# A change to a kernel

A Trainium2 kernel in Tile for eight cores. Each change is traced through the code before it is run; then its result is given, and at the end why.

## The inputs

From the reference program:

~~~python
D_MODEL = 1024
BATCH = 1
SEQ = 256
DEPTH = 2
GRID_W = 64
CTX_LEN = 256
N_EVEN = (DEPTH + 1) // 2
N_ODD = DEPTH // 2
N_MOD = 9
DEEPNORM_ALPHA = (2.0 * DEPTH) ** 0.25
DEEPNORM_BETA = (8.0 * DEPTH) ** -0.25
LN_EPS = 1e-5
RMS_EPS = 1e-6
MACARON_WEIGHT = 0.5
FFN_HIDDEN = ((8 * D_MODEL // 3 + 255) // 256) * 256
HYENA_WIDTH = D_MODEL // 2
HYENA_ORDER = 2
HYENA_FILTERS = HYENA_ORDER - 1
HYENA_PROJ = (HYENA_ORDER + 1) * HYENA_WIDTH
HYENA_BANDS = 16
HYENA_EMB = 1 + 2 * HYENA_BANDS
HYENA_FILTER_HIDDEN = 64
HYENA_FAST_DECAY = 0.3
HYENA_SLOW_DECAY = 1.5
HYENA_TARGET = 1e-2
GLA_WIDTH = D_MODEL - HYENA_WIDTH
GLA_HEADS = 4
GLA_DV = GLA_WIDTH // GLA_HEADS
GLA_DK = GLA_DV // 2
GLA_QK = GLA_HEADS * GLA_DK
GLA_RANK = 16
GLA_TAU = 16.0
GLA_CHUNK = 64
EVEN_SIZES = (HYENA_PROJ, GLA_QK, GLA_QK, GLA_WIDTH, GLA_WIDTH, GLA_RANK, GLA_RANK)
EVEN_IN = HYENA_PROJ + 2 * GLA_QK + 2 * GLA_WIDTH + 2 * GLA_RANK
ATTN_HEAD_DIM = 128
ATTN_KV_HEADS = 2
~~~

The reference program's inputs, by name, type and shape, before any split over the cores:

~~~text
x: bfloat16 [1, 256, 1024]
c: bfloat16 [1, 1024]
ctx: bfloat16 [1, 256, 1024]
c_ctx: bfloat16 [1024]
ada_w: bfloat16 [2, 1024, 9216]
ada_b: bfloat16 [2, 9216]
ln_g: bfloat16 [2, 3, 1024]
ln_b: bfloat16 [2, 3, 1024]
ffn_w1: bfloat16 [2, 2, 1024, 5632]
ffn_w2: bfloat16 [2, 2, 2816, 1024]
even_w_in: bfloat16 [1, 1024, 3104]
even_w_out: bfloat16 [1, 1024, 1024]
hyena_conv_w: bfloat16 [1, 3, 1536]
hyena_conv_b: bfloat16 [1, 1536]
hyena_f_w1: bfloat16 [1, 33, 64]
hyena_f_b1: bfloat16 [1, 64]
hyena_f_fr1: bfloat16 [1, 64]
hyena_f_w2: bfloat16 [1, 64, 64]
hyena_f_b2: bfloat16 [1, 64]
hyena_f_fr2: bfloat16 [1, 64]
hyena_f_w3: bfloat16 [1, 64, 1024]
hyena_f_b3: bfloat16 [1, 1024]
hyena_skip: bfloat16 [1, 1, 512]
gla_gate_up: bfloat16 [1, 2, 16, 256]
gla_gate_b: bfloat16 [1, 2, 256]
gla_norm_g: bfloat16 [1, 128]
attn_w_in: bfloat16 [1, 1024, 1536]
attn_w_out: bfloat16 [1, 1024, 1024]
attn_q_norm: bfloat16 [1, 128]
attn_k_norm: bfloat16 [1, 128]
~~~

## The kernel

This version passes the check below. Parts that the changes do not touch are left out, as marked.

~~~python
import math
import ml_dtypes
import numpy as np
import concourse.bass as bass
from concourse import mybir
ACT = mybir.ActivationFunctionType
ALU = mybir.AluOpType
AX = mybir.AxisListType
BF = mybir.dt.bfloat16
F32 = mybir.dt.float32
I32 = mybir.dt.int32
U16 = mybir.dt.uint16
G8 = [list(range(8))]
ALPHA = (2.0 * 2) ** 0.25
LN_EPS = 1e-5
RMS_EPS = 1e-6
FF = 2816
HF = 352
SZ = (128, 128, 96)
TWO_PI = 2.0 * math.pi
MAGIC = 12582912.0
RSQRT_SEED = float(0x5F3759DF)
def input_shard_spec():
    c8 = ("core_a", "core_b", "hbm")
    return {
        "ffn_w2": (None, None, c8, None),
        "attn_w_out": (None, c8, None),
    }
def _consts():
    f = np.float32
    L = 256
# ... lines 32 to 52 left out
    sb = (tp < tk).astype(f)
    one = np.ones((128, 1), f)
# ... lines 55 to 58 left out
    col = np.tile(np.arange(64, dtype=f), 4)
# ... lines 60 to 81 left out
def kernel(tc, ins, outs):
    nc = tc.nc
    out = outs[0]
    C = {k: nc.inline_tensor(v, name="kc_" + k) for k, v in _consts().items()}
# ... lines 86 to 90 left out
    V, S, P, T = nc.vector, nc.scalar, nc.gpsimd, nc.tensor
    from contextlib import ExitStack
    with ExitStack() as es:
        wp = es.enter_context(tc.sbuf_pool(name="wp", bufs=1))
        rot = es.enter_context(tc.sbuf_pool(name="rot", bufs=2))
        r1 = es.enter_context(tc.sbuf_pool(name="r1", bufs=1))
        ps_gu = es.enter_context(tc.psum_pool(name="ps_gu", bufs=2))
        ps_y = es.enter_context(tc.psum_pool(name="ps_y", bufs=2))
        ps_u = es.enter_context(tc.psum_pool(name="ps_u", bufs=2))
        ps_m = es.enter_context(tc.psum_pool(name="ps_m", bufs=2))
        def sb(name, shape, dt=BF):
            return wp.tile(list(shape), dt, name=name)
        SINGLE = ("osq", "ors", "ln_xc", "ln_rs", "snd", "rcv", "aT", "ac", "h0", "h1", "sn_", "we", "wo", "ga_", "la", "ot", "rp_", "pe", "pn")
        def rt(tag, shape, dt=BF):
            return (r1 if tag.startswith(SINGLE) else rot).tile(list(shape), dt, name=tag)
        def gu():
            return ps_gu.tile([128, 512], F32, name="gu")
        def py():
            return ps_y.tile([128, 512], F32, name="py")
        def pu():
            return ps_u.tile([128, 512], F32, name="pu")
        def pm(dt=F32):
            return ps_m.tile([128, 512 if dt == F32 else 1024], dt, name="pm")
        class Model:
            t = 0.0
            acc = 0.0
            last = None
            trig = None
            mile = None
            a0 = None
        md = Model()
        def after_(inst, other):
            tc.add_manual_dep(
                inst.ins,
                other.ins.name,
                mybir.DependencyInfo(mybir.DependencyClass.Sync, mybir.DependencyReason.DATA),
                reason="pace",
            )
        def keep_warm(n, behind=None):
            p = py()
            for i in range(n):
                x = T.matmul(p[:, 0:256], ident[:, 128:256], ident[:], start=True, stop=True)
                if i == 0 and behind is not None:
                    after_(x, behind)
            md.last = x
            md.t += 0.12 * n
        def mm(out_, lhsT, rhs, start=True, stop=True):
            n = 1
            for d in rhs.shape[1:]:
                n *= d
            md.acc += max(n, 56) * (4.0 if lhsT.dtype == F32 else 1.0) / 2400.0 * 1.2
            md.last = T.matmul(out_, lhsT, rhs, start=start, stop=stop)
        def tp(out_, in_, idn):
            md.acc += 128 / 2400.0 * 1.2
            md.last = T.transpose(out_, in_, idn)
        def after(inst, other):
            tc.add_manual_dep(
                inst.ins,
                other.ins.name,
                mybir.DependencyInfo(mybir.DependencyClass.Sync, mybir.DependencyReason.DATA),
                reason="paced load",
            )
        warm = sb("warm", [128, 1], F32)
        V.memset(warm[:], 0.0)
        rowA = sb("rowA", [32, 128])
        V.memset(rowA[:], 0.0)
        crow = sb("crow", [16, 128])
        S.dma_start(out=crow[0:8, :], in_=ins["c"].rearrange("b (k p) -> (b k) p", p=128))
        S.dma_start(out=crow[8:16, :], in_=ins["c_ctx"].rearrange("(k p) -> k p", p=128))
        ident = sb("ident", [128, 256])
        ld(out=ident[:], in_=C["pi"][:, :])
        I = ident[:, 128:256]
        PERM = ident[:, 0:128]
        groups = [(0, 0, 2), (0, 2, 3), (0, 5, 4), (1, 0, 5), (1, 5, 4)]
        ada_sb, adab_sb = {}, {}
        def load_ada(gi):
            l, s0, n = groups[gi]
            w = rt("adaw", [128, 8, n * 128])
            ada_sb[gi] = w
            bt = sb(f"adab{gi}", [1, n * 128])
            adab_sb[gi] = bt
            def piece(k0, kn):
                return lambda: [ld(out=w[:, k0 : k0 + kn, :], in_=ins["ada_w"][l, k0 * 128 : (k0 + kn) * 128, bass.ds(pid * (n * 128) + s0 * 1024, n * 128)].rearrange("(k p) f -> p k f", p=128))]
            def bias():
                return [ld(out=bt[:], in_=ins["ada_b"][l : l + 1, bass.ds(pid * (n * 128) + s0 * 1024, n * 128)])]
            ps = [(0.397 * n, piece(0, 4)), (0.397 * n, piece(4, 4)), (0.05, bias)]
            return ps
        def now(pieces):
            r = []
            for _, f in pieces:
                r += f()
            return r
        now(load_ada(0))
        xin = {}
        for st, nm in ((1, "ctx"), (0, "x")):
            xin[st] = rt(f"snd{st}", [128, 2, 1024])
            ld(out=xin[st][:], in_=ins[nm][0].rearrange("(c p) f -> p c f", p=128))
        W1, W2 = {}, {}
        def load_w1(l, j):
            w = rot.tile([128, 8, 704], BF, name="w1")
            W1[l, j] = w
            def piece(h, kh):
                return lambda: [
                    ld(
                        out=w[:, kh * 4 : kh * 4 + 4, h * HF : (h + 1) * HF],
                        in_=ins["ffn_w1"][l, j, kh * 512 : kh * 512 + 512, bass.ds(pid * HF + h * FF, HF)].rearrange("(k p) f -> p k f", p=128),
                    )
                ]
            return [(1.1, piece(h, kh)) for h in range(2) for kh in range(2)]
        def load_w2(l, j):
            w = rot.tile([128, 3, 1024], BF, name="w2")
            W2[l, j] = w
            return [
                (0.8, lambda: [ld(out=w[:, 0, :], in_=ins["ffn_w2"][l, j, 0:128, :])]),
                (0.8, lambda: [ld(out=w[:, 1, :], in_=ins["ffn_w2"][l, j, 128:256, :])]),
                (0.6, lambda: [ld(out=w[0:96, 2, :], in_=ins["ffn_w2"][l, j, 256:352, :])]),
            ]
        w100 = now(load_w1(0, 0))
        xown = rt("ac", [64, 1024])
        ld(out=xown[0:32, :], in_=ins["x"][0, bass.ds(pid * 32, 32), :])
        ld(out=xown[32:64, :], in_=ins["ctx"][0, bass.ds(pid * 32, 32), :])
        rowB = sb("rowB", [128, 128])
        P.memset(rowB[:], 0.0)
        ld(out=rowB[0:48, :], in_=ins["ln_g"].rearrange("l s (k p) -> (l s k) p", p=128))
        ld(out=rowB[48:96, :], in_=ins["ln_b"].rearrange("l s (k p) -> (l s k) p", p=128))
        ld(out=rowB[96:105, 0:64], in_=ins["hyena_conv_w"].rearrange("a t (s c) -> (a t s) c", s=3)[:, bass.ds(pid * 64, 64)])
        ld(out=rowB[105:108, 0:64], in_=ins["hyena_conv_b"].rearrange("a (s c) -> (a s) c", s=3)[:, bass.ds(pid * 64, 64)])
        ld(out=rowB[108:109, 0:64], in_=ins["hyena_skip"][0, :, bass.ds(pid * 64, 64)])
        ld(out=rowB[109:110, 0:64], in_=ins["gla_norm_g"][:, bass.ds(half * 64, 64)])
        now(load_ada(1))
        now(load_w2(0, 0))
        fw3 = sb("fw3", [65, 128])
        dec = sb("dec", [128, 2, 64], F32)
        CS = sb("CS", [128, 2, 512])
        GT = sb("GT", [128, 2, 2, 256])
        we = rt("we", [128, 8, 544])
        HYC, QC, GC, LC, KC, VC = 0, 192, 256, 320, 352, 416
        GUw = sb("GUw", [128, 128])
        P.memset(GUw[:], 0.0)
        GL = sb("GL", [128, 516], F32)
        TF, TB, SF, SB_ = (GL[:, i * 128 : (i + 1) * 128] for i in range(4))
        EXF, EXB = GL[:, 512:514], GL[:, 514:516]
        MK = sb("MK", [128, 256], U16)
        wo = rt("wo", [128, 2, 1024])
        RP = sb("RP", [128, 2, 256])
        def lde(c0, n, expr):
            return lambda: [ld(out=we[:, :, c0 : c0 + n], in_=ins["even_w_in"][0, :, bass.ds(expr, n)].rearrange("(k p) f -> p k f", p=128))]
        def ld_f3(h):
            return lambda: [
                ld(out=fw3[0:64, h * 64 : h * 64 + 64], in_=ins["hyena_f_w3"][0, :, bass.ds(pid * 64 + h * 512, 64)]),
                ld(out=fw3[64:65, h * 64 : h * 64 + 64], in_=ins["hyena_f_b3"][:, bass.ds(pid * 64 + h * 512, 64)]),
            ]
        def ld_gu(b0, d):
            cc = slice(d * 64, d * 64 + 64)
            return lambda: [
                ld(out=GUw[b0 + 16 * d : b0 + 16 * d + 16, cc], in_=ins["gla_gate_up"][0, d, :, bass.ds(head * 64, 64)]),
                ld(out=GUw[b0 + 32 : b0 + 33, cc], in_=ins["gla_gate_b"][0, d : d + 1, bass.ds(head * 64, 64)]),
            ]
        def one(out_, in_):
            return lambda: [ld(out=out_, in_=in_)]
        now([(0, ld_f3(0)), (0, ld_f3(1))])
        now([(0, one(dec[:], C["decay"][:, bass.ds(pid * 64, 64)].rearrange("(c p) f -> p c f", p=128)))])
        paced = []
        paced += [
            (0.76, one(CS[:], C["cs"][:, :].rearrange("(c p) f -> p c f", p=128))),
            (0.73, lde(GC, 64, pid * 64 + 2560)),
            (0.45, one(we[:, :, LC : LC + 32], ins["even_w_in"][0].rearrange("(k p) f -> p k f", p=128)[:, :, 3072:3104])),
            (0.73, lde(QC, 64, head * 64 + 1536)),
            (0.1, ld_gu(0, 0)),
            (0.1, ld_gu(0, 1)),
            (0.73, lde(KC, 64, head * 64 + 1792)),
            (0.73, lde(VC, 64, pid * 64 + 2048)),
            (0.73, lde(VC + 64, 64, head * 128 + 2048 + 64 - half * 64)),
            (0.8, one(GL[:], C["gl"][:, :])),
            (0.2, one(MK[:], C["masks"][:, :])),
            (0.1, ld_gu(64, 0)),
            (0.1, ld_gu(64, 1)),
        ]
        paced += load_ada(2)
        paced += [(0.73, lde(HYC + 64 * p, 64, pid * 64 + 512 * p)) for p in range(3)]
        paced += [(0.79, one(GT[:], C["gt"][:, :, :].rearrange("(c p) r f -> p c r f", p=128)))]
        for st in (0, 1):
            for part, r0 in ((0, 0), (1, 512)):
                b0 = 64 * (st ^ part)
                paced += [(0.4, one(wo[b0 : b0 + 64, st, :], ins["even_w_out"][0, bass.ds(pid * 64 + r0, 64), :]))]
        def later_loads():
            paced.extend(load_w1(0, 1))
            paced.extend(load_w2(0, 1))
            paced.extend(load_ada(3))
            paced.extend(load_w1(1, 0))
            paced.extend(load_w2(1, 0))
            wa = rt("we", [128, 8, 384])
            for c0, ex in ((0, pid * 128), (128, kvh * 128 + 1024), (256, kvh * 128 + 1280)):
                paced.append((0.8, one(wa[:, :, c0 : c0 + 128], ins["attn_w_in"][0, :, bass.ds(ex, 128)].rearrange("(k p) f -> p k f", p=128))))
            paced.append((0.4, one(RP[:], C["rope"][:, :].rearrange("p (c f) -> p c f", c=2))))
            wao = rt("wo", [128, 1024])
            paced.append((0.8, one(wao[:], ins["attn_w_out"][0])))
            paced.extend(load_ada(4))
            paced.extend(load_w1(1, 1))
            paced.extend(load_w2(1, 1))
            return wa, wao
        wa, wao = later_loads()
        onesD = sb("onesD", [128, 128])
        P.memset(onesD[:], 1.0 / 1024.0)
        onesV = sb("onesV", [128, 128])
        P.memset(onesV[:], 1.0 / 128.0)
        one2 = sb("one2", [1, 4])
        P.memset(one2[:], 0.0)
        P.memset(one2[:, 0:2], 1.0)
        ones1 = sb("ones1", [128, 1], F32)
        P.memset(ones1[:], 1.0)
        att_sb = {}
        for st in (0, 1):
            att_sb[st] = sb(f"att{st}", [128, 2, 2, 128])
            P.memset(att_sb[st][:], 0.0)
        lo_sb = {}
        for st in (0, 1):
            lo_sb[st] = sb(f"lo{st}", [128, 256])
            P.memset(lo_sb[st][:], 1.0)
        Sst = sb("Sst", [128, 4, 128])
        P.memset(Sst[:], 0.0)
        eps_rms = sb("eps_rms", [128, 1], F32)
        P.memset(eps_rms[:], RMS_EPS)
        man = es.enter_context(tc.manual_schedule(engines={mybir.EngineType.PE, mybir.EngineType.Activation}))
        S.preload_act_table_set("silu_and_others")
        pa = pm(BF)
        tp(pa[:, 0:16], crow[:], I[0:16, 0:16])
        scf = sb("scf", [128, 8, 2], F32)
        S.activation(scf[:].rearrange("p k s -> p s k"), pa[:, 0:16].rearrange("p (s k) -> p s k", s=2), ACT.Silu)
        fT = sb("fT", [33, 256], F32)
        S.dma_start(out=fT[:], in_=C["featsT"][:, :])
        fw1b, fw2b = sb("fw1b", [33, 64]), sb("fw2b", [64, 64])
        S.dma_start(out=fw1b[:], in_=ins["hyena_f_w1"][0])
        S.dma_start(out=fw2b[:], in_=ins["hyena_f_w2"][0])
        for r, nm in enumerate(["hyena_f_b1", "hyena_f_fr1", "hyena_f_b2", "hyena_f_fr2"]):
            S.dma_start(out=rowA[16 + r : 17 + r, 0:64], in_=ins[nm][:, :])
        for r, nm in enumerate(["attn_q_norm", "attn_k_norm"]):
            S.dma_start(out=rowA[20 + r : 21 + r, :], in_=ins[nm][:, :])
        scT = sb("scT", [128, 8, 2, 2])
        V.tensor_copy(scT[:, :, 0, :], scf[:])
        V.tensor_tensor(scT[:, :, 1, :], scf[:], scT[:, :, 0, :], ALU.subtract)
        def exch(dst, src, stream, **kw):
            with ExitStack() as sx:
                if md.trig is not None:
                    sx.enter_context(tc.issue_after(md.trig))
                cc = sx.enter_context(tc.collective(replica_groups=G8, shared_outs=[dst], sems=1, stream=stream))
                (r,) = cc.sems
                n = cc.remote_dma_broadcast_einops(dst, src, remote_sem=r, **kw)
                md.trig = [i for i in nc.cur_bb.bb.instructions if "HostgenTrigger" in type(i).__name__][-1]
                cc.wait_inc(r, n, acquire=[dst])
        def allgather(dst, src, stream):
            exch(dst, src, stream, repeat="R p f -> S p R f")
        def alltoall(dst, src, stream):
            exch(dst, src, stream, rearrange="R p S f -> S p R f")
        warmed = sb("warmed", [128, 8, 1], F32)
        allgather(warmed[:], warm[:], "warm")
        MODS = {}
        def ada(gi):
            l, s0, n = groups[gi]
            w, bt = ada_sb[gi], adab_sb[gi]
            p = pm()
            own = sb(f"adao{gi}", [128, n * 2], F32)
            for i in range(n):
                o = p[:, 4 * i : 4 * i + 4]
                mm(o, bt[:, i * 128 : (i + 1) * 128], one2[:], start=True, stop=False)
                for k in range(8):
                    mm(o, w[:, k, i * 128 : (i + 1) * 128], scT[:, k].rearrange("p h s -> p (h s)"), start=False, stop=(k == 7))
            V.tensor_reduce(own[:].rearrange("p (i s) -> p i s", s=2), p[:, 0 : 4 * n].rearrange("p (i h s) -> p i s h", h=2, s=2), axis=AX.X, op=ALU.add)
            full = sb(f"adaf{gi}", [128, 8, n * 2], F32)
            allgather(full[:], own[:], "ada")
            v = full[:].rearrange("p r (i s) -> p (r i) s", s=2)
            for s in range(n):
                MODS[l, s0 + s] = v[:, s * 8 : s * 8 + 8, :]
            return own
        ada(0)
        for w_ in w100:
            after(w_, md.last)
        sc0 = sb("sc0", [128, 8, 2], F32)
        V.tensor_scalar(sc0[:], MODS[0, 1], 1.0, None, ALU.add)
        a0, a0p = {}, {}
        for st in (1, 0):
            a0[st] = rt(f"aT{st}", [128, 8, 256])
            for dg in range(2):
                p = (gu if dg == 0 else py)()
                pb = p[:].bitcast(BF).rearrange("p (d t) -> p d t", d=4)
                a0p[st, dg] = pb
                for d in range(4):
                    for c in range(2):
                        tp(pb[:, d, c * 128 : c * 128 + 128], xin[st][:, c, (dg * 4 + d) * 128 : (dg * 4 + d + 1) * 128], I)
        for st in (1, 0):
            for dt in range(8):
                src = a0p[st, dt // 4][:, dt % 4, :]
                if dt < 4:
                    md.a0 = V.tensor_scalar(a0[st][:, dt, :], src, sc0[:, dt, st : st + 1], MODS[0, 0][:, dt, st : st + 1], ALU.mult, ALU.add)
                else:
                    S.activation(a0[st][:, dt, :], src, ACT.Identity, scale=sc0[:, dt, st : st + 1], bias=MODS[0, 0][:, dt, st : st + 1])
        z = {}
        def load_z():
            pz = pu()
            pzb = pz[:].bitcast(BF)[:, 0:512].rearrange("p (d t) -> p d t", d=8)
            for dt in range(8):
                tp(pzb[:, dt, :], xown[:, dt * 128 : (dt + 1) * 128], I[0:64, 0:64])
            for st in (0, 1):
                z[st] = rt(f"z{st}", [128, 8, 32], F32)
                S.copy(z[st][:], pzb[:, :, st * 32 : st * 32 + 32])
        wk = pu()
        for _ in range(14):
            mm(wk[:, 0:256], I, ident[:])
        parB = sb("parB", [128, 128], F32)
        parA = sb("parA", [128, 32], F32)
        qng, kng = parA[:, 20:21], parA[:, 21:22]
        def load_parA():
            pa2 = pm(BF)
            tp(pa2[:, 0:32], rowA[:], I[0:32, 0:32])
            with tc.issue_after(md.a0.ins):
                V.tensor_copy(parA[:], pa2[:, 0:32])
        def load_parB():
            with tc.issue_after(md.a0.ins):
                V.tensor_copy(rowB[96:128, 64:128], rowB[96:128, 0:64])
            pb_ = pm(BF)
            tp(pb_[:, 0:128], rowB[:], I)
            V.tensor_copy(parB[:], pb_[:, 0:128])
        def lng(l, s):
            i = (l * 3 + s) * 8
            return parB[:, i : i + 8], parB[:, 48 + i : 56 + i]
        GATES, NEXT = {}, {}
        def prep_gate(l, s, f, E=V):
            g = sb(f"gate{l}{s}", [128, 8, 2], F32)
            E.tensor_scalar(g[:], MODS[l, 3 * s + 2], f, None, ALU.mult)
            GATES[l, s] = g
        def prep_next(l, s, l2, s2, E=V):
            g, b = lng(l, s)
            gb = g.unsqueeze(2).broadcast_to([128, 8, 2])
            bb = b.unsqueeze(2).broadcast_to([128, 8, 2])
            t = sb(f"nt{l}{s}", [128, 8, 2], F32)
            gp = sb(f"ng{l}{s}", [128, 8, 2], F32)
            bp = sb(f"nb{l}{s}", [128, 8, 2], F32)
            E.tensor_scalar(t[:], MODS[l2, 3 * s2 + 1], 1.0, None, ALU.add)
            E.tensor_tensor(out=gp[:], in0=t[:], in1=gb, op=ALU.mult)
            E.tensor_tensor(out=bp[:], in0=t[:], in1=bb, op=ALU.mult)
            E.tensor_tensor(out=bp[:], in0=bp[:], in1=MODS[l2, 3 * s2], op=ALU.add)
            NEXT[l, s] = (gp, bp)
        fw1, fw2 = sb("fw1", [33, 64], F32), sb("fw2", [64, 64], F32)
        P.tensor_copy(fw1[:], fw1b[:])
        P.tensor_copy(fw2[:], fw2b[:])
        hA = sb("hA", [65, 256], F32)
        hB = sb("hB", [65, 256])
        P.memset(hB[64:65, :], 1.0)
        def sine(dst, src, b, fr):
            u = rt("la", [64, 256], F32)
            w = rt("ga_a", [64, 256], F32)
            V.tensor_scalar(u[:], src, parA[0:64, b : b + 1], parA[0:64, fr : fr + 1], ALU.add, ALU.mult)
            V.tensor_scalar(w[:], u[:], 1.0 / TWO_PI, MAGIC, ALU.mult, ALU.add)
            V.tensor_scalar(w[:], w[:], -MAGIC, -TWO_PI, ALU.add, ALU.mult)
            V.tensor_tensor(w[:], w[:], u[:], ALU.add)
            V.tensor_scalar(w[:], w[:], math.pi * (1 - 1e-7), -math.pi * (1 - 1e-7), ALU.min, ALU.max)
            S.activation(dst, w[:], ACT.Sin)
        KH = {}
        invn = sb("invn", [128, 1], F32)
        def hyena_filter():
            p = pm()
            mm(p[0:64, 0:256], fw1[:], fT[:], start=True, stop=True)
            sine(hA[0:64, :], p[0:64, 0:256], 16, 17)
            yield 4.0
            p = pm()
            mm(p[0:64, 0:256], fw2[:], hA[0:64, :], start=True, stop=True)
            sine(hB[0:64, :], p[0:64, 0:256], 18, 19)
            yield 4.0
            p = pm()
            for c in range(2):
                mm(p[:, c * 128 : c * 128 + 128], hB[:, c * 128 : c * 128 + 128], fw3[:], start=True, stop=True)
            k = sb("kfb", [128, 2, 2, 64], F32)
            V.tensor_tensor(k[:], p[:, 0:256].rearrange("p (c d f) -> p c d f", c=2, d=2), dec[:].unsqueeze(2).broadcast_to([128, 2, 2, 64]), ALU.mult)
            V.memset(k[0:1, 0, 1, :], 0.0)
            kq = sb("kq", [128, 2, 2, 64], F32)
            S.activation(kq[:].rearrange("p a b c -> p (a b c)"), k[:].rearrange("p a b c -> p (a b c)"), ACT.Square)
            e = sb("ke", [128, 2, 64])
            o = sb("ko", [128, 2, 64])
            V.tensor_tensor(e[:], k[:, :, 0, :], k[:, :, 1, :], ALU.add)
            V.tensor_tensor(o[:], k[:, :, 0, :], k[:, :, 1, :], ALU.subtract)
            yield 2.0
            p = pm()
            for b0 in (0, 64):
                i = 0
                for c in range(2):
                    for d in range(2):
                        mm(p[b0 : b0 + 64, 0:1], kq[:, c, d, :], ones1[:], start=(i == 0), stop=(i == 3))
                        i += 1
            nrm = sb("nrm", [128, 1], F32)
            V.tensor_scalar(nrm[:], p[:, 0:1], 1e-6, None, ALU.add)
            rsqrt(invn[:], nrm[:], 1, "kn")
            p = pm()
            pv = p[:].rearrange("p (f r c) -> p f r c", f=2, r=2)
            for ft in range(2):
                for r, src in ((0, e), (1, o)):
                    for c in range(2):
                        mm(pv[:, ft, r, 0:64], CS[:, c, r * 256 + ft * 128 : r * 256 + ft * 128 + 128], src[:, c, :], start=(c == 0), stop=(c == 1))
            for r, nm in ((0, "KR"), (1, "KI")):
                kk = sb(nm, [128, 2, 2, 128], F32)
                KH[nm] = kk
                for ri in range(2):
                    src = pv[:, :, r, 0:64].unsqueeze(2).broadcast_to([128, 2, 2, 64])
                    dst = kk[:, :, ri, :].rearrange("p f (s c) -> p f s c", s=2)
                    if ri == 0:
                        S.copy(dst, src)
                    else:
                        V.tensor_copy(dst, src)
        def rsqrt(dst, v, n, tag):
            y = rt("rsy" + tag, [128, n], F32)
            t = rt("rst" + tag, [128, n], F32)
            V.tensor_scalar(y[:].bitcast(I32), v.bitcast(I32), -0.5, RSQRT_SEED, ALU.mult, ALU.add)
            for it in range(2):
                V.tensor_tensor(t[:], y[:], y[:], ALU.mult)
                V.scalar_tensor_tensor(t[:], t[:], -0.5, v, ALU.mult, ALU.mult)
                V.scalar_tensor_tensor(dst if it == 1 else y[:], t[:], 1.5, y[:], ALU.add, ALU.mult)
        def send_partial(st, gate, f, rcv):
            snd = rt(f"snd{st}", [128, 8, 8, 32])
            if st in zlater:
                zlater.pop(st)()
            for dp in range(4):
                p = py()
                for i in range(2):
                    f(p[:, i * 256 : (i + 1) * 256], dp * 2 + i)
                for i in range(2):
                    dt = dp * 2 + i
                    src = p[:, i * 256 : (i + 1) * 256].rearrange("p (s t) -> p s t", s=8)
                    if dp != 2:
                        S.activation(snd[:, :, dt, :], src, ACT.Copy, scale=gate[:, dt, st : st + 1])
                    else:
                        V.tensor_scalar(snd[:, :, dt, :], src, gate[:, dt, st : st + 1], None, ALU.mult)
                if dp < 3:
                    yield ("tail", 0.0)
            yield ("tail", 0.8)
            alltoall(rcv[:], snd[:].rearrange("p s d t -> p s (d t)"), f"a2a{st}")
            yield ("tail", 2.6)
        zlater = {}
        def ln_tail(st, rcv, l, s, aT, last=False):
            p = pu()
            for r in range(8):
                mm(p[:, 0:256], I, rcv[:, r, :], start=(r == 0), stop=(r == 7))
            u = rt("ln_u", [128, 8, 32], F32)
            V.scalar_tensor_tensor(u[:].rearrange("p d t -> p (d t)"), z[st][:].rearrange("p d t -> p (d t)"), ALPHA, p[:, 0:256], ALU.mult, ALU.add)
            uq = rt("ln_uq", [128, 8, 2, 32])
            V.tensor_copy(uq[:, :, 0, :], u[:])
            S.activation(uq[:, :, 1, :], u[:], ACT.Square)
            yield ("tail", 0.8)
            stt = p[:, 256:320]
            for dt in range(8):
                mm(stt, onesD[:], uq[:, dt].rearrange("p c t -> p (c t)"), start=(dt == 0), stop=(dt == 7))
            msq = rt("ln_m2", [128, 32], F32)
            S.activation(msq[:], stt[:, 0:32], ACT.Square)
            v = rt("ln_v", [128, 32], F32)
            V.scalar_tensor_tensor(v[:], stt[:, 32:64], LN_EPS, msq[:], ALU.add, ALU.subtract)
            xc = rt(f"ln_xc{st}", [128, 8, 32], F32)
            V.tensor_tensor(xc[:], u[:], stt[:, 0:32].unsqueeze(1).broadcast_to([128, 8, 32]), ALU.subtract)
            rstd = rt(f"ln_rs{st}", [128, 32], F32)
            g, b = lng(l, s)
            if not last:
                gp, bp = NEXT[l, s]
                xg = rt("ln_xg", [128, 8, 32], F32)
                V.tensor_tensor(xg[:], xc[:], gp[:, :, st].unsqueeze(2).broadcast_to([128, 8, 32]), ALU.mult)
            rsqrt(rstd[:], v[:], 32, "ln")
            rb = rstd[:].unsqueeze(1).broadcast_to([128, 8, 32])
            zn = rt(f"z{st}", [128, 8, 32], F32)
            if not last:
                t = rt("ln_t", [128, 8, 32], F32)
                V.tensor_tensor(t[:], xg[:], rb, ALU.mult)
                ao = rt("ln_ao", [128, 8, 32])
                md.mile = V.tensor_tensor(ao[:], t[:], bp[:, :, st].unsqueeze(2).broadcast_to([128, 8, 32]), ALU.add)
            n = rt("ln_n", [128, 8, 32], F32)
            def update_z():
                V.tensor_tensor(n[:], xc[:], rb, ALU.mult)
                V.tensor_tensor(n[:], n[:], g.unsqueeze(2).broadcast_to([128, 8, 32]), ALU.mult)
                V.tensor_tensor(zn[:], n[:], b.unsqueeze(2).broadcast_to([128, 8, 32]), ALU.add)
                z[st] = zn
            if last:
                update_z()
                return
            zlater[st] = update_z
            yield ("tail", 3.4)
            allgather(aT[:].rearrange("p r d t -> p r (d t)"), ao[:].rearrange("p d t -> p (d t)"), f"ag{st}")
            yield 2.9
        def ffn(st, l, j, rhs, gate):
            w1, w2 = W1[l, j], W2[l, j]
            h = rt(f"h{st}", [128, 3, 256])
            for t in range(3):
                n = SZ[t]
                p = gu()
                for e in range(2):
                    for k in range(8):
                        mm(p[0:n, e * 256 : e * 256 + 256], w1[:, k, e * HF + t * 128 : e * HF + t * 128 + n], rhs(k), start=(k == 0), stop=(k == 7))
                    if e == 0:
                        yield "mid"
                sg = rt("sg", [128, 256], F32)
                S.activation(sg[0:n, :], p[0:n, 0:256], ACT.Silu)
                V.tensor_tensor(h[0:n, t, :], sg[0:n, :], p[0:n, 256:512], ALU.mult)
                yield 0.0 if t < 2 else ("tail", 0.8)
            done(("silu", l, j, st), 0.0)
            def f(o, dt):
                for t in range(3):
                    n = SZ[t]
                    mm(o, w2[0:n, t, dt * 128 : (dt + 1) * 128], h[0:n, t, :], start=(t == 0), stop=(t == 2))
            rcv = rt(f"rcv{st}", [128, 8, 256])
            yield ("wait", ("gate", l, 0 if j == 0 else 2))
            yield from send_partial(st, GATES[l, 0 if j == 0 else 2], f, rcv)
            return rcv
        def new_aT(st):
            return rt(f"aT{st}", [128, 8, 8, 32])
        def rhs_of(aT):
            return lambda k: aT[:, :, k, :]
        def tok_contig(aT):
            ac = rt("ac", [128, 8, 256])
            V.tensor_copy(ac[:, 0:4].rearrange("p d (r t) -> p d r t", r=8), aT[:, :, 0:4, :].rearrange("p r d t -> p d r t"))
            V.tensor_copy(ac[:, 4:8].rearrange("p d (r t) -> p d r t", r=8), aT[:, :, 4:8, :].rearrange("p r d t -> p d r t"))
            return ac
        HG = {st: sb(f"HG{st}", [128, 256]) for st in (0, 1)}
        def hrow(st):
            return slice(0, 64) if st == 0 else slice(64, 128)
        def grow(st):
            return slice(64, 128) if st == 0 else slice(0, 64)
        sil = sb("sil", [128, 256], F32)
        qin, kin, vsb, exx, dS = {}, {}, {}, {}, {}
        def gla_a(st, aT, filler=None):
            rhs = rhs_of(aT)
            r = grow(st)
            lo_r = slice(64, 96) if st == 1 else slice(0, 32)
            lo_k = slice(64, 97) if st == 1 else slice(0, 33)
            p = gu()
            if st == 1:
                for k in range(8):
                    mm(p[0:96, 0:256], we[:, k, GC : GC + 96], rhs(k), start=(k == 0), stop=(k == 7))
            else:
                for k in range(8):
                    mm(p[0:32, 0:256], we[:, k, LC : LC + 32], rhs(k), start=(k == 0), stop=(k == 7))
                    mm(p[64:128, 0:256], we[:, k, GC : GC + 64], rhs(k), start=(k == 0), stop=(k == 7))
            V.tensor_copy(lo_sb[st][lo_r, :], p[lo_r, 0:256])
            gg = rt("ga_g", [128, 256], F32)
            S.copy(gg[r, :], p[r, 0:256])
            yield ("lock", 0.0)
            pqk = gu()
            for k in range(8):
                mm(pqk[0:64, 0:256], we[:, k, QC : QC + 64], rhs(k), start=(k == 0), stop=(k == 7))
                mm(pqk[64:128, 0:256], we[:, k, QC : QC + 64], rhs(k), start=(k == 0), stop=(k == 7))
            yield ("lock", 0.0)
            px = pm()
            for c in range(2):
                mm(px[:, c * 128 : c * 128 + 128], lo_sb[st][lo_k, c * 128 : c * 128 + 128], GUw[lo_k, :])
            x = px[:, 0:256]
            la = rt("la", [128, 256], F32)
            S.activation(la[:], x, ACT.Abs)
            S.activation(la[:], la[:], ACT.Exp, scale=-1.0)
            S.activation(la[:], la[:], ACT.Ln, bias=1.0)
            lg = rt("lg", [128, 2, 128], F32)
            V.scalar_tensor_tensor(lg[:].rearrange("p c d -> p (c d)"), x, 0.0, la[:], ALU.min, ALU.subtract)
            for k in range(8):
                mm(pqk[0:64, 256:512], we[:, k, KC : KC + 64], rhs(k), start=(k == 0), stop=(k == 7))
                mm(pqk[64:128, 256:512], we[:, k, KC : KC + 64], rhs(k), start=(k == 0), stop=(k == 7))
            yield ("lock", 0.0)
            ac = tok_contig(aT)
            pvk = py()
            pv = pvk[:, 0:384].rearrange("p (c f) -> p c f", c=2)
            for c in range(2):
                if c == 1:
                    yield ("lock", 0.0)
                for k in range(8):
                    mm(pv[:, c, :], ac[:, k, c * 128 : c * 128 + 128], we[:, k, KC : KC + 192], start=(k == 0), stop=(k == 7))
            vsb[st] = sb(f"vsb{st}", [128, 2, 128])
            if st == 1:
                S.copy(vsb[st][:], pv[:, :, 64:192])
            else:
                S.copy(vsb[st][:, :, 0:64], pv[:, :, 128:192])
                S.copy(vsb[st][:, :, 64:128], pv[:, :, 64:128])
            if filler:
                filler()
            yield ("lock", 0.0)
            pb = pm()
            p2 = pm()
            for c in range(2):
                cc = slice(c * 128, c * 128 + 128)
                mm(pb[0:64, cc], lg[:, c, 0:64], TF)
                mm(pb[64:128, cc], lg[:, c, 64:128], TB)
            for c in range(2):
                mm(p2[:, c * 128 : c * 128 + 64], SF, lg[:, c, 0:64])
                mm(p2[:, c * 128 + 64 : c * 128 + 128], SB_, lg[:, c, 64:128])
            for c in range(2):
                mm(p2[0:64, 256 + 2 * c : 258 + 2 * c], lg[:, c, 0:64], EXF)
                mm(p2[64:128, 256 + 2 * c : 258 + 2 * c], lg[:, c, 64:128], EXB)
            ep = rt("ep", [128, 256], F32)
            em = rt("em", [128, 256], F32)
            ks = rt("ks", [128, 2, 2, 64], F32)
            exx[st] = sb(f"exx{st}", [128, 2, 2], F32)
            S.activation(ep[:], pb[:, 0:256], ACT.Exp)
            S.activation(em[:], pb[:, 0:256], ACT.Exp, scale=-1.0)
            S.activation(ks[:].rearrange("p c d f -> p (c d f)"), p2[:, 0:256], ACT.Exp)
            S.activation(exx[st][:].rearrange("p c e -> p (c e)"), p2[:, 256:260], ACT.Exp)
            qin[st] = sb(f"qin{st}", [128, 256])
            kin[st] = sb(f"kin{st}", [128, 256])
            V.scalar_tensor_tensor(qin[st][:], pqk[:, 0:256], 0.125, ep[:], ALU.mult, ALU.mult)
            V.tensor_tensor(kin[st][:], pqk[:, 256:512], em[:], ALU.mult)
            kst = sb(f"kst{st}", [128, 2, 2, 64])
            V.tensor_tensor(kst[:], pv[:, :, 0:64].unsqueeze(2).broadcast_to([128, 2, 2, 64]), ks[:], ALU.mult)
            yield ("lock", 1.6)
            for d in range(2):
                p = pm()
                rr = slice(d * 64, d * 64 + 64)
                for c in range(2):
                    cc = slice(c * 128, c * 128 + 128)
                    mm(p[:, cc], kin[st][rr, cc], qin[st][rr, cc])
                V.copy_predicated(
                    att_sb[st][:, d],
                    MK[:, d * 128 : d * 128 + 128].unsqueeze(1).broadcast_to([128, 2, 128]),
                    p[:, 0:256].rearrange("p (c f) -> p c f", c=2),
                )
            p = pu()
            for c in range(2):
                mm(p[:, c * 128 : c * 128 + 128], kst[:, c].rearrange("p d f -> p (d f)"), vsb[st][:, c, :])
            dS[st] = sb(f"dS{st}", [128, 2, 128], F32)
            S.copy(dS[st][:].rearrange("p c e -> p (c e)"), p[:, 0:256])
            ga = rt("ga_a", [128, 256], F32)
            gl = rt("rp_w0", [128, 256], F32)
            S.activation(ga[r, :], gg[r, :], ACT.Abs)
            S.activation(ga[r, :], ga[r, :], ACT.Exp, scale=-1.0)
            S.activation(ga[r, :], ga[r, :], ACT.Ln, bias=1.0)
            V.scalar_tensor_tensor(gl[r, :], gg[r, :], 0.0, ga[r, :], ALU.min, ALU.subtract)
            S.activation(gl[r, :], gl[r, :], ACT.Exp)
            V.tensor_tensor(sil[r, :], gl[r, :], gg[r, :], ALU.mult)
        Sx = sb("Sx", [128, 128], F32)
        S2 = sb("S2", [128, 128], F32)
        def states_ctx():
            for d in range(2):
                r = slice(d * 64, d * 64 + 64)
                a, b = (0, 1) if d == 0 else (1, 0)
                ec, dc = exx[1], dS[1]
                V.tensor_scalar(Sst[r, b, :], dc[r, a, :], ec[r, b, 0:1], None, ALU.mult)
                for o, q in ((0, 64), (64, 0)):
                    V.scalar_tensor_tensor(Sx[r, o : o + 64], dc[r, a, q : q + 64], ec[r, b, 1:2], dc[r, b, q : q + 64], ALU.mult, ALU.add)
        def states_main():
            for d in range(2):
                r = slice(d * 64, d * 64 + 64)
                a, b = (0, 1) if d == 0 else (1, 0)
                em, dm = exx[0], dS[0]
                V.tensor_scalar(Sst[r, 2 + a, :], Sx[r, :], em[r, a, 0:1], None, ALU.mult)
                V.scalar_tensor_tensor(S2[r, :], Sx[r, :], em[r, a, 1:2], dm[r, a, :], ALU.mult, ALU.add)
                V.tensor_scalar(Sst[r, 2 + b, :], S2[r, :], em[r, b, 0:1], None, ALU.mult)
        def gla_out(st):
            r = grow(st)
            p = gu()
            for c in range(2):
                cc = slice(c * 128, c * 128 + 128)
                mm(p[:, cc], vsb[st][:, c, :], att_sb[st][:, 0, c, :], start=True, stop=False)
# ... lines 741 to 776 left out
        def hyena_rest():
# ... lines 778 to 790 left out
            A = sb("hA_", [128, 2, 2, 128], F32)
            B = sb("hB_", [128, 2, 2, 128], F32)
# ... lines 793 to 795 left out
            Y = sb("hY", [128, 2, 2, 128])
# ... lines 797 to 811 left out
        def w_out(st):
            def f(o, dt):
                mm(o, wo[:, st, dt * 128 : (dt + 1) * 128], HG[st][:])
            rcv = rt(f"rcv{st}", [128, 8, 256])
            yield from send_partial(st, GATES[0, 1], f, rcv)
            return rcv
# ... lines 818 to 836 left out
        def attn_v(st, aT):
            ac = tok_contig(aT)
            p = py()
            for c in range(2):
                for k in range(8):
                    mm(p[:, c * 128 : c * 128 + 128], ac[:, k, c * 128 : c * 128 + 128], wa[:, k, 256:384], start=(k == 0), stop=(k == 7))
            S.copy(vat[:, st * 2 : st * 2 + 2, :].rearrange("p c f -> p (c f)"), p[:, 0:256])
        def attn_ctx(aT):
            rhs = rhs_of(aT)
            p = gu()
            for k in range(8):
                mm(p[:, 0:256], wa[:, k, 128:256], rhs(k), start=(k == 0), stop=(k == 7))
            kat[1] = sb("kat1", [128, 256])
            g = rms_scale([p[:, 0:256]], "c")
            next(g)
            attn_v(1, aT)
            (rs,) = next(g)
            V.scalar_tensor_tensor(kat[1][:], p[:, 0:256], kng, rs[:], ALU.mult, ALU.mult)
            yield 0.0
# ... lines 856 to 921 left out
            def f(o, dt):
                mm(o, wao[:, dt * 128 : (dt + 1) * 128], oT[:])
# ... lines 924 to 926 left out
        DONE = {}
        LAT = {}
        AT = {}
        def done(key, lat):
            DONE[key] = md.t + md.acc + lat
# ... lines 932 to 1024 left out
        def run(tasks):
            st = [dict(g=g, ready=r, prio=i, tail=False, wait=None) for i, (g, r) in enumerate(tasks)]
            lock = None
            owner = None
            next_load = [10.0]
            while st:
                cand = []
                for x in st:
                    if x["wait"] is not None:
                        if x["wait"] not in DONE:
                            continue
                        x["ready"] = max(x["ready"], DONE[x["wait"]])
                        x["wait"] = None
                    if lock is not None and x is not lock and not x["tail"]:
                        continue
                    cand.append(x)
                assert cand, "no runnable task"
                x = min(cand, key=lambda x: (max(x["ready"], md.t), not x["tail"], x is not lock, x["prio"]))
                gap = x["ready"] - md.t
                if gap > 0.6 and md.t > 14.0 and (lock is None or owner != "long" or x is lock):
                    t0 = md.t
                    n = int(min(gap, 3.0) * 0.45 / 0.12)
                    if n >= 2:
                        keep_warm(n)
                    if gap > 3.0 and md.mile is not None:
                        n = int(min(gap - 2.5, 3.5) * 0.5 / 0.12)
                        keep_warm(n, md.mile)
# ... lines 1052 to 1058 left out
                md.acc = 0.0
                x["tail"] = False
                if x is lock and owner != "long":
                    lock = None
                try:
# ... lines 1064 to 1076 left out
                elif isinstance(y, tuple) and y[0] == "unlock":
                    lock, owner = None, None
                    x["ready"] = md.t + y[1]
                elif isinstance(y, tuple) and y[0] == "tail":
                    x["tail"] = True
                    x["ready"] = md.t + y[1]
                elif isinstance(y, tuple):
# ... lines 1084 to 1090 left out
        PACE = 1.5
        md.t = 13.0
# ... lines 1093 to 1107 left out
~~~

## The check

Each version is built for the chip and then run in the instruction-level simulator with its race detector on. The run must end, and the outputs must be finite and agree with the reference within bounds. A version can fail by a data race, a semaphore race, a deadlock, NaN or inf, wrong values, a read of memory that it has not written, or a refusal by the build. The simulator fills memory that was never written with NaN and refuses most reads of bytes that still belong to an earlier tile. Tile gives a tile its slot at its first write; tiles of one tag take their slots in the order in which the code first writes them, while other ready work may be reordered; a deadlock over slots is found when the kernel is built.

## Change 1, to the kernel above

~~~diff
--- before.py
+++ after.py
@@ -549,7 +549,10 @@
                 gp, bp = NEXT[l, s]
                 xg = rt("ln_xg", [128, 8, 32], F32)
                 V.tensor_tensor(xg[:], xc[:], gp[:, :, st].unsqueeze(2).broadcast_to([128, 8, 32]), ALU.mult)
-            rsqrt(rstd[:], v[:], 32, "ln")
+            with ExitStack() as sx:
+                if md.trig is not None:
+                    sx.enter_context(tc.issue_after(md.trig))
+                md.trig = P.tensor_scalar(rstd[:], v[:], -0.5, None, ALU.pow).ins
             rb = rstd[:].unsqueeze(1).broadcast_to([128, 8, 32])
             zn = rt(f"z{st}", [128, 8, 32], F32)
             if not last:
@@ -567,7 +570,7 @@
                 update_z()
                 return
             zlater[st] = update_z
-            yield ("tail", 3.4)
+            yield ("tail", 2.4)
             allgather(aT[:].rearrange("p r d t -> p r (d t)"), ao[:].rearrange("p d t -> p (d t)"), f"ag{st}")
             yield 2.9
         def ffn(st, l, j, rhs, gate):
~~~

### Trace

1. The diff by hunk.
   - Hunk 1, in `ln_tail`: the call `rsqrt(rstd[:], v[:], 32, "ln")` on VectorE becomes one GpSimd `tensor_scalar(rstd, v, -0.5, None, ALU.pow)`. It is issued under `tc.issue_after(md.trig)`, and its instruction becomes the new `md.trig`. It touches `rstd` [128,32] F32 (tag `ln_rs{st}`, pool r1) and `v` [128,32] F32 (tag `ln_v`, pool rot). Tags `rsyln` and `rstln` lose their tiles.
   - Hunk 2: `yield ("tail", 3.4)` becomes `yield ("tail", 2.4)`, a number used by the `run` model.

2. Operands of the new instruction. `v` and `rstd` come from `rt`, so from SBUF pools; `stt` in PSUM is read only by VectorE and ScalarE. GpSimd therefore meets no PSUM operand. Both are F32, 128 partitions by 32 elements, matching `rsqrt(..., 32, ...)`. `op0` takes the immediate -0.5 and `ALU.pow` gives v^(-0.5), the same quantity as the removed Newton steps. The Trainium skill does not say whether GpSimd executes a pow ALU operation; this remains a residual risk of the build.

3. Value and sign. `v = (E[u²] + LN_EPS) - msq`. The square is of bf16-rounded inputs: `uq[:, :, 0]` is u in bf16 and `uq[:, :, 1]` is Square(u) in bf16. Could v be negative, so that pow gives NaN? The layer input is ALPHA·z plus the sum of the eight cores' partials, with variance of order 1 or more over 1024 features; rounding errors average to far below that. v stays clearly positive, and pow is at least as exact as two Newton steps.

4. The type of `md.trig`. Old writes are `md.trig = [i for i in nc.cur_bb.bb.instructions if "HostgenTrigger" ...][-1]`, an instruction object. The new write is `P.tensor_scalar(...).ins`. Elsewhere `tc.issue_after(md.a0.ins)` takes the `.ins` of a VectorE builder result, so the type matches. `issue_after` adds a NoSync edge to instructions traced on the same engine as the given one. Is the trigger on GpSimd? The trigger's engine is set inside a helper not printed; if it is another engine, the block simply adds no edge for P.

5. Chain of edges. Trace order for one stream: alltoall trigger T1, P pow, allgather trigger T2. Pow gets an edge behind the last trigger, and T2 gets one behind pow. For two interleaved streams: trigger a2a0, trigger a2a1, pow st0, ag0, pow st1, ag1, or other interleavings; every edge goes from later to earlier trace order. Can a cycle arise? Every data edge also points from later to earlier, so none arises from the chain. The remaining question is a GpSimd pow held on data while a trigger behind it is needed elsewhere: pow st1 waits on `v`, which waits on `rcv1`, which waits on a2a1's trigger on all cores. That trigger was traced before pow st1, since `send_partial` finishes before `ln_tail` starts. All cores run one program with one trace order, so the earliest unfinished trigger always has its predecessors finished.

6. Does replacing `md.trig` drop an order between triggers? Formerly T2 was directly behind T1. Now T2 is behind pow, and pow is behind T1. If all are on GpSimd, the queue order T1, pow, T2 holds transitively. `issue_after` exempts ready signals of collectives, as before.

7. Data ordering across engines. `v` is written by V, read by P, `rstd` written by P, then read by V through `rb` in `V.tensor_tensor(t[:], xg[:], rb, ALU.mult)` and in `update_z`. Tile tracks these accesses and emits the semaphores; the manual schedule covers only `PE` and `Activation`, so P and V are left to Tile. Does a cross-core Q7 hazard apply? Core k reads and writes its own 16 partitions of both, and the producer is V.

8. Slots. `ln_v` has two buffers; its release now waits on P. `ln_rs0` and `ln_rs1` have one each; the last reader is `update_z`, popped by `zlater.pop(st)()` in the next `send_partial` on the same stream, before the next `ln_tail`. The next pow st waits for V's reads, all traced earlier. Removed `rsyln` and `rstln` only free space; tag `"kn"` keeps its own.

9. Hunk 2. The latency alters the greedy choice in `run`, part of which is left out, so trace order may change between tasks. Some dependencies between tasks are carried by `DONE`, with waits, and by `lock`; others, such as `NEXT[l, s]` in `ln_tail`, have no wait and rest on the order that `run` picks. Pool tags per stream keep their order inside one generator; the shared tag `pm` is written and read in blocks between yields. In `ln_tail`, `p = pu()` spans one yield, with two buffers; its last reads follow at the next step. The new number shifts when ag is traced, still after `ao` is written. At `last`, the function returns before that yield, and `update_z` reads `rstd` from P.

10. Weighing. No printed line gives a race, missing write or cycle. The riskiest access is V's read of `rstd` through `rb` after P's write; Tile's tracking of `rstd` closes it. Residual doubt lies in pow on GpSimd and in the reordered trace. The forecast is a pass.

Verdict before the run: it passes the check (chance of passing: 77 in 100).

### Result

The version was refused by the build.

~~~text
AssertionError: tensor_scalar on nc.gpsimd: op0=pow and op1=bypass must each be one of bypass, add, subtract, mult, max, min, is_equal, is_gt, is_ge, is_le, is_lt, the Pool engine's TENSOR_SCALAR op set (neuron-cc: NCC_IXCG966 "Instruction engine check failed (Pool)"; a bit-vector op pair is a Vector-engine-only form there, NCC_IBIR766). not_equal and the bit-vector ops run on nc.vector.tensor_scalar; divide, pow, mod and abs_max on neither engine's tensor_scalar
~~~

## Trying a fix

The build stops at a `tensor_scalar` on `nc.gpsimd` with `op0=pow` and `op1=bypass`. The only printed one is `P.tensor_scalar(rstd[:], v[:], -0.5, None, ALU.pow)`, put into `ln_tail` by hunk 1; its `None` is the bypass. Step 2 left this open as a residual risk. The message names the Pool set, in which pow is missing, and adds that neither engine's `tensor_scalar` has pow, so moving the line to VectorE cures nothing. A repair has to form v^(-0.5) from `mult` and `add` while the work stays on GpSimd. Two Newton steps do this there. The int32 seed stays on VectorE, where the version above already passes with it. The last Newton instruction becomes `md.trig`. No other printed line uses pow.

~~~diff
--- before.py
+++ after.py
@@ -550,8 +550,16 @@
                 xg = rt("ln_xg", [128, 8, 32], F32)
                 V.tensor_tensor(xg[:], xc[:], gp[:, :, st].unsqueeze(2).broadcast_to([128, 8, 32]), ALU.mult)
+            ny = rt("rsyln", [128, 32], F32)
+            nw = rt("rstln", [128, 32], F32)
+            V.tensor_scalar(ny[:].bitcast(I32), v[:].bitcast(I32), -0.5, RSQRT_SEED, ALU.mult, ALU.add)
             with ExitStack() as sx:
                 if md.trig is not None:
                     sx.enter_context(tc.issue_after(md.trig))
-                md.trig = P.tensor_scalar(rstd[:], v[:], -0.5, None, ALU.pow).ins
+                for it in range(2):
+                    P.tensor_tensor(out=nw[:], in0=ny[:], in1=ny[:], op=ALU.mult)
+                    P.tensor_tensor(out=nw[:], in0=nw[:], in1=v[:], op=ALU.mult)
+                    P.tensor_scalar(nw[:], nw[:], -0.5, 1.5, ALU.mult, ALU.add)
+                    x = P.tensor_tensor(out=rstd[:] if it == 1 else ny[:], in0=nw[:], in1=ny[:], op=ALU.mult)
+                md.trig = x.ins
             rb = rstd[:].unsqueeze(1).broadcast_to([128, 8, 32])
             zn = rt(f"z{st}", [128, 8, 32], F32)
~~~

Every GpSimd `tensor_scalar` here now uses only `mult` and `add`, and the Newton arithmetic equals that of `rsqrt`. The two scratch tiles take the tags and sizes the kernel had before, so the space total returns to the passing one. Eight GpSimd instructions replace one; Tile orders their data. The open risks are the edges through `md.trig`, if the triggers sit on another engine, and the trace order that 2.4 gives. A pass is more likely than not. Chance of passing: 80 in 100.

The patched version passed the check.

The run confirms that the refusal is gone and the values hold with the seed on VectorE and two Newton steps on GpSimd; the patched version was not run on a chip. It cures the fault and keeps 2.4, but gives up the single instruction and part of the move off VectorE. "A repair has to form v^(-0.5) from `mult` and `add`" is too strong: the message bars `pow` from `tensor_scalar` alone. No run tested the 2.4 alone.

## Why change 1 failed

The deciding rule is the builder's: each ALU operation of a `tensor_scalar` on GpSimd must be in the Pool engine's set for that form, whatever the shapes, dtypes and scheduling edges. It comes from the message. Before the change these lines were protected by `rsqrt`, which ran on VectorE with `ALU.mult` and `ALU.add` as its only operations.

On a chip. The build refuses this version, so no program exists and nothing reaches a chip.

The trace in hindsight. Step 2 reached the right place and went wrong there. Its statement that "`ALU.pow` gives v^(-0.5)" is false for this instruction, which the build refuses. It called the operation "a residual risk of the build" and moved on, and step 10 left that risk as residual doubt, took V's read of `rstd` as the riskiest access, and forecast a pass, which was false.

The printed code gave a warning, not proof: the kernel's `rsqrt` computes inverse square roots by a bit seed and two rounds of `ALU.mult` and `ALU.add`, and no printed line used `pow` before the change.

Step 3's "at least as exact as two Newton steps" was asserted without a source. Its "The square is of bf16-rounded inputs" is false: `S.activation(uq[:, :, 1, :], u[:], ACT.Square)` squares the F32 `u`, and only the result is rounded to bf16; this played no part in the refusal. Step 6 called the order T1, pow, T2 transitive, which holds only if the trigger sits on GpSimd, as it says itself. Step 7's engine split is the case of start partition 0, which `rstd` and `v` meet. The patched version passed with the edges through `md.trig` and the 2.4 in place, and no second fault showed.

To carry over. When a change moves arithmetic to GpSimd with a new ALU operation, check that the operation is in the set the builder allows for that instruction form on that engine; here `pow` was refused in `tensor_scalar`, while Newton steps made of `mult` and `add` were accepted.
